# A change to a kernel

A Trainium2 kernel in raw Bass. Each change is traced through the code before it is run; then its result is given, and at the end why.

## The inputs

From the reference program:

~~~python
D_MODEL = 1024
BATCH = 1
SEQ = 1024
DEPTH = 2
CHUNK = 64
Q_BLOCK = 128
F32 = jnp.float32
HEAD_DIM = 64
N_HEADS_SB = 8
N_HEADS_FOX = 8
FORGET_BIAS = 3.0
N_HEADS_DSA = 16
DSA_LATENT = 192
DSA_ROPE = 64
DSA_KEY_DIM = DSA_ROPE + DSA_LATENT
DSA_V_HEAD = 64
IDX_HEADS = 16
IDX_DIM = 64
IDX_TOPK = 256
IDX_SCALE = (IDX_HEADS * IDX_DIM) ** -0.5
ROPE_THETA = 500000.0
D_FF = 2816
CONV_WIDTH = 3
LN_EPS = 1e-5
ALPHA = (2 * DEPTH) ** 0.25
BETA = (8 * DEPTH) ** -0.25
W_IN_AB = 3 * (N_HEADS_SB + N_HEADS_FOX) * HEAD_DIM + N_HEADS_FOX
W_IN_C = N_HEADS_DSA * DSA_KEY_DIM + DSA_ROPE + DSA_LATENT + IDX_HEADS * IDX_DIM + IDX_DIM + IDX_HEADS
kernel_name = 'hybrid_stickbreak_fox_dsa_convffn'
_drawn_inputs = setup_inputs
def setup_inputs(seed: int = 0) -> dict:
    key = jax.random.key(seed)
    ks = jax.random.split(key, 32)
    nrm = lambda k, shape, scale: jax.random.normal(k, shape, F32) * scale
    offsets = jax.random.randint(ks[1], (BATCH, 1), 0, 4096, dtype=jnp.int32)
    positions = (offsets + jnp.arange(SEQ, dtype=jnp.int32)[None, :]).astype(jnp.int32)
    inp = {'x': nrm(ks[0], (BATCH, SEQ, D_MODEL), 1.0), 'positions': positions}
    d_in = D_MODEL ** -0.5
    inp['l0_w_in'] = nrm(ks[2], (D_MODEL, W_IN_AB), d_in)
    inp['l0_b_f'] = FORGET_BIAS + nrm(ks[3], (N_HEADS_FOX,), 0.1)
    inp['l0_w_o'] = nrm(ks[4], (D_MODEL, D_MODEL), d_in * BETA)
    inp['l0_ln1_g'] = 1.0 + nrm(ks[5], (D_MODEL,), 0.02)
    inp['l0_ln1_b'] = nrm(ks[6], (D_MODEL,), 0.02)
    inp['l0_w_up'] = nrm(ks[7], (D_MODEL, 2 * D_FF), d_in)
    inp['l0_conv_w'] = nrm(ks[8], (CONV_WIDTH, D_FF), CONV_WIDTH ** -0.5)
    inp['l0_conv_b'] = nrm(ks[9], (D_FF,), 0.02)
    inp['l0_w_down'] = nrm(ks[10], (D_FF, D_MODEL), D_FF ** -0.5 * BETA)
    inp['l0_ln2_g'] = 1.0 + nrm(ks[11], (D_MODEL,), 0.02)
    inp['l0_ln2_b'] = nrm(ks[12], (D_MODEL,), 0.02)
    inp['l1_w_in'] = nrm(ks[13], (D_MODEL, W_IN_C), d_in)
    inp['l1_w_uv'] = nrm(ks[14], (N_HEADS_DSA, DSA_LATENT, DSA_V_HEAD), DSA_LATENT ** -0.5)
    inp['l1_w_o'] = nrm(ks[15], (N_HEADS_DSA * DSA_V_HEAD, D_MODEL), (N_HEADS_DSA * DSA_V_HEAD) ** -0.5 * BETA)
    inp['l1_ln1_g'] = 1.0 + nrm(ks[16], (D_MODEL,), 0.02)
    inp['l1_ln1_b'] = nrm(ks[17], (D_MODEL,), 0.02)
    inp['l1_w_up'] = nrm(ks[18], (D_MODEL, 2 * D_FF), d_in)
    inp['l1_conv_w'] = nrm(ks[19], (CONV_WIDTH, D_FF), CONV_WIDTH ** -0.5)
    inp['l1_conv_b'] = nrm(ks[20], (D_FF,), 0.02)
    inp['l1_w_down'] = nrm(ks[21], (D_FF, D_MODEL), D_FF ** -0.5 * BETA)
    inp['l1_ln2_g'] = 1.0 + nrm(ks[22], (D_MODEL,), 0.02)
    inp['l1_ln2_b'] = nrm(ks[23], (D_MODEL,), 0.02)
    return inp
def setup_inputs(seed=0):
    import zlib
    import numpy as np
    out = dict(_drawn_inputs(seed))
    spreads = {}
    factors = {'l0_b_f': 64.0,
     'l0_conv_b': 8.0,
     'l0_ln2_g': 2.688,
     'l1_ln1_g': 2.785,
     'l1_ln1_b': 2.782,
     'l1_conv_b': 8.0,
     'l1_ln2_g': 7.971,
     'l1_ln2_b': 8.211}
    for name, (base, spread) in spreads.items():
        noise = np.random.default_rng([zlib.crc32(name.encode()), seed]).standard_normal(out[name].shape)
        drawn = base * np.exp(spread * noise) if base else spread * noise
        out[name] = __import__('jax').numpy.asarray(drawn.astype(out[name].dtype))
    for name, factor in factors.items():
        out[name] = (out[name] * factor).astype(out[name].dtype)
    return out
~~~

## The kernel

This version passes the check below. Parts that the changes do not touch are left out, as marked.

~~~python
import numpy as np
from contextlib import ExitStack
import concourse.bass as bass
from concourse import mybir
F32 = mybir.dt.float32
BF16 = mybir.dt.bfloat16
I32 = mybir.dt.int32
ALU = mybir.AluOpType
ACT = mybir.ActivationFunctionType
AX = mybir.AxisListType
P = 128
D_MODEL = 1024
SEQ = 1024
DEPTH = 2
KT = D_MODEL // P
TB = SEQ // P
HALF = SEQ // 2
CHUNK = 64
HEAD_DIM = 64
N_SB = 8
N_FOX = 8
N_PAIRS = (N_SB + N_FOX) // 2
N_DSA = 16
LATENT = 192
ROPE = 64
# ... lines 26 to 29 left out
IDX_SCALE = float(IDX_HEADS * IDX_DIM) ** -0.5
SB_SCALE = float(HEAD_DIM) ** -0.5
DSA_SCALE = float(KEY_DIM) ** -0.5
THETA = 500000.0
D_FF = 2816
FT = D_FF // P
ALPHA = float((2 * DEPTH) ** 0.25)
LN_EPS = 1e-5
MASKED = -1e30
# ... lines 39 to 45 stand in the diff
def query_block(t):
    return TB - 1 - t % TB
# ... lines 48 to 50 left out
def since(first, n):
    return first + max(n, 0)
def before(pair, step, back):
    return (pair, step - back) if step >= back else (pair - 1, step - back + STEPS)
def trailing(pair, slot, kind, prev, lag, after_turn=None):
# ... lines 56 to 62 left out
def wait_if(eng, semaphore, value):
    if not isinstance(value, int) or value > 0:
        eng.wait_ge(semaphore, value)
def wait_apart(eng, always, *waits):
    values = [(s, v if isinstance(v, int) else eng.to_reg(v)) for s, v in waits]
    eng.wait_ge(*always)
    for s, v in values:
        wait_if(eng, s, v)
class Feed:
    def __init__(self, uses, used, dram, pieces, iters, counted=True):
        self.dram, self.pieces, self.iters = dram, pieces, iters
        self.base, self.used_base = dict(uses), dict(used)
        self.order, self.per_iter = [], {s: 0 for s in range(SLOTS)}
        for slot, _ in pieces:
            self.order.append(self.per_iter[slot])
            self.per_iter[slot] += 1
        for s in range(SLOTS):
            uses[s] += iters * self.per_iter[s]
            if counted:
                used[s] += iters * self.per_iter[s]
    def slot(self, n):
        return self.pieces[n][0]
    def use(self, n, i):
        slot = self.slot(n)
        return self.base[slot] + i * self.per_iter[slot] + self.order[n]
    def used(self, n, i):
        slot = self.slot(n)
        return self.used_base[slot] + i * self.per_iter[slot] + self.order[n]
def program(nc, t_in, out):
    with ExitStack() as ctx:
        start = (nc.sbuf_base + 63) // 64 * 64
        KB = 1024
# ... lines 95 to 107 left out
        def sem(name):
            layer_sems.append(nc.alloc_semaphore(name))
            return layer_sems[-1]
# ... lines 111 to 115 left out
        ident = keep("ident", [P, P], F32)
# ... lines 117 to 119 left out
        ln_mv = keep("ln_mv", [P, TB, 2], F32)
        ln_rstd = keep("ln_rstd", [P, TB], F32)
        ln_shift = keep("ln_shift", [P, TB], F32)
# ... lines 123 to 131 left out
        w_hi = [wroom(f"w_hi{s}", [P, KT * P], BF16) for s in range(SLOTS)]
        w_lo = [wroom(f"w_lo{s}", [P, KT * P], BF16) for s in range(SLOTS)]
        xt_hi = wroom("xt_hi", [P, KT, SEQ], BF16)
        xt_lo = wroom("xt_lo", [P, KT, SEQ], BF16)
        res_at = wroom.at
        x_res = wroom("x_res", [P, TB, D_MODEL], F32)
        arena = wroom.at
        ps = ctx.enter_context(nc.psum_tensor("ps", [P, 8, 512], F32))
        def banks(b):
            return ps[:, b:b + 2, :].rearrange("p a n -> p (a n)")
        w_loaded = [sem(f"w_loaded{s}") for s in range(SLOTS)]
        w_cast = [sem(f"w_cast{s}") for s in range(SLOTS)]
        w_split = [sem(f"w_split{s}") for s in range(SLOTS)]
        w_used = [sem(f"w_used{s}") for s in range(SLOTS)]
        layer_sems.clear()
        uses = {s: 0 for s in range(SLOTS)}
        used = {s: 0 for s in range(SLOTS)}
        feed_qkv = Feed(uses, used, lambda n, i: t_in["l0_qkv"][3 * i + n], [(0, 1024), (1, 1024), (2, 1024)],
                        N_PAIRS, counted=False)
# ... lines 151 to 174 stand in the diff
            sp.dma_start(w_stage[slot][:, 0:cols], feed.dram(n, i)).then_inc(w_loaded[slot], 16)
        def load_first(sp, feed):
            for n in range(len(feed.pieces)):
                if feed.order[n] == 0:
                    load_piece(sp, feed, n, 0)
        def load_rest(sp, feed):
            for n in range(len(feed.pieces)):
                if feed.order[n] > 0:
                    load_piece(sp, feed, n, 0)
            if feed.iters > 1:
                with sp.Fori(1, feed.iters) as i:
                    for n in range(len(feed.pieces)):
                        load_piece(sp, feed, n, i)
# ... lines 188 to 196 left out
        def split_first(pool, feed, ns=range(SLOTS)):
            for n in range(len(feed.pieces)):
                if feed.order[n] == 0 and feed.slot(n) in ns:
                    split_piece(pool, feed, n, 0)
# ... lines 201 to 208 left out
        def products(pe, feed, n, i, bank, act_hi, act_lo, k0, k1, first, last):
            slot = feed.slot(n)
            pe.wait_ge(w_split[slot], feed.use(n, i) + 1)
            for k in range(k0, k1):
                wh = w_hi[slot][:, (k - k0) * P:(k - k0 + 1) * P]
                wl = w_lo[slot][:, (k - k0) * P:(k - k0 + 1) * P]
                for m, (w, a) in enumerate(((wh, act_hi), (wh, act_lo), (wl, act_hi))):
                    for h in range(2):
                        mm = pe.matmul(ps[:, bank + h, :], w, a[:, k, h * HALF:(h + 1) * HALF],
# ... lines 218 to 238 stand in the diff
                wh, wl = w_hi[slot][:, k * P:(k + 1) * P], w_lo[slot][:, k * P:(k + 1) * P]
                for m, (w, a) in enumerate(((wh, xt_hi), (wh, xt_lo), (wl, xt_hi))):
                    mm = pe.matmul(ps[:, bank + h, :], w, a[:, k, h * HALF:(h + 1) * HALF],
                                   start=(k == 0 and m == 0), stop=(k == KT - 1 and m == 2))
            return mm
# ... lines 244 to 267 left out
        room = Room(arena)
# ... lines 269 to 392 left out
        room = Room(arena)
        mix_hi = room("mix_hi", [P, KT, SEQ], BF16)
        mix_lo = room("mix_lo", [P, KT, SEQ], BF16)
# ... lines 396 to 409 left out
        s_sfree = sem("score_bank_read")
# ... lines 411 to 415 left out
        s_pv, s_oh, s_ol = sem("pv_ready"), sem("mix_hi_written"), sem("mix_lo_written")
# ... lines 417 to 503 left out
            def turn(self, pe, pair, t, weights, ready, in_parts):
                pe.wait_ge(weights, ready)
                for n, j0, m in batch_list(t):
                    wait_if(pe, self.lo, BATCHES * pair + n - 1)
                    for j in range(m):
                        dst, cols = ps[:, 5 + n % 2, j * P:(j + 1) * P], slice((j0 + j) * P, (j0 + j + 1) * P)
                        if in_parts:
                            for a, part in enumerate(self.parts[t % 4]):
                                mm = pe.matmul(dst, part[:, cols], ident_b[:, :], start=(a == 0), stop=(a == 1))
                        else:
                            mm = pe.transpose(dst, self.prob[t % 4][:, cols], ident[:, :])
                    mm.then_inc(self.made, 1)
# ... lines 516 to 534 left out
        parts0 = [[sb(f"prob_{n}{b}", [P, SEQ], BF16, z_at[b] + 2 * KB * a) for a, n in enumerate(("hi", "lo"))]
                  for b in range(4)]
# ... lines 537 to 544 left out
        def pair_tensor(pe, pair, kind, prev, project):
            for slot in slots_of(kind, prev, 5):
# ... lines 547 to 573 left out
                for part, cuts in enumerate((((0, 3), (0, 1)), ((3, TB), (1, TB // 2)))):
# ... lines 575 to 581 left out
                    if part == 0:
                        pe.wait_ge(turning.lo, BATCHES * p + batches_through(4 * group + 3))
                        wait_if(pe, s_ol, 4 * p + group)
                    for j in range(*cuts[g]):
                        qs = max(0, j - 4) * P if g == 0 else j * P
                        ends = j == (TB, TB // 2)[g] - 1
                        for m, (v, pt) in enumerate(((v_hi, pt_hi), (v_lo, pt_hi), (v_hi, pt_lo))):
                            mm = pe.matmul(ps[hh * 64:hh * 64 + 64, 7, qs:512], v[:, j, hh * 64:hh * 64 + 64],
                                           pt[g][:, j, qs:512], start=(j == 0 and m == 0),
                                           stop=(ends and m == 2), skip_group_check=True)
# ... lines 592 to 599 stand in the diff
                if kind_then == "sb":
                    turning.turn(pe, p, t, s_wsb, STEPS * p + t + 1, False)
                elif kind_then == "fox":
                    turning.turn(pe, p, t, s_wfox, STEPS * (p - N_SB // 2) + t + 1, True)
# ... lines 604 to 828 left out
        def heads_vector(dve):
# ... lines 830 to 841 left out
                make_current_v(dve, hh, 0)
# ... lines 843 to 1024 stand in the diff
            conv = [room(f"conv{a}_{tag}", [P, SEQ], F32) for a in range(2)]
            conv_w = sb(f"conv_w_{tag}", [P, FT * 4], F32, 2560)
            assert keep.at <= 2560
            s_cw, s_zero = sem(f"{tag}_conv_w"), sem(f"{tag}_gate_pad")
            s_gt, s_cv, s_ge, s_hm, s_hh, s_hl = [sem(f"{tag}_{n}") for n in
                ("gate_copied", "conv_step", "gelu", "hidden", "hidden_hi", "hidden_lo")]
            def sync_program(sp):
                sp.dma_start(conv_w[:, :], conv_rows).then_inc(s_cw, 16)
                load_rest(sp, feed)
                load_first(sp, next_feed)
            def gpsimd_program(pool):
                for a in range(2):
                    pool.memset(gate[a][:, 0:2], 0.0).then_inc(s_zero, 1)
# ... lines 1038 to 1045 stand in the diff
                        products(pe, feed, 2 * a, i, 4 * a, xt_hi, xt_lo, 0, KT, True, True)
                        pe.wait_ge(s_hm, 2 * i - 1 + a)
                        products(pe, feed, 2 * a + 1, i, 4 * a + 2, xt_hi, xt_lo, 0, KT, True, True)
            def scalar_program(act):
                with act.Fori(0, feed.iters) as i:
                    for a in range(2):
                        act.wait_ge(w_used[2 * a], feed.used(2 * a, i) + 1)
                        act.wait_ge(s_cv, 3 * (2 * i))
                        act.activation(gate[a][:, 2:SEQ + 2], banks(4 * a), ACT.Copy).then_inc(s_gt, 1)
# ... lines 1055 to 1058 left out
            def vector_program(dve):
                dve.wait_ge(s_cw, 16)
                dve.wait_ge(s_zero, 2)
                with dve.Fori(0, feed.iters) as i:
                    for a in range(2):
# ... lines 1064 to 1068 left out
                        dve.tensor_scalar(conv[a][:, :], gate[a][:, 0:SEQ], tap(0), tap(3), ALU.mult,
                                          ALU.add).then_inc(s_cv, 1)
                        dve.wait_ge(s_cv, 3 * m + 1)
                        dve.scalar_tensor_tensor(conv[a][:, :], gate[a][:, 1:SEQ + 1], tap(1), conv[a][:, :],
                                                 ALU.mult, ALU.add).then_inc(s_cv, 1)
                        dve.wait_ge(s_cv, 3 * m + 2)
                        dve.scalar_tensor_tensor(conv[a][:, :], gate[a][:, 2:SEQ + 2], tap(2), conv[a][:, :],
                                                 ALU.mult, ALU.add).then_inc(s_cv, 1)
                        dve.wait_ge(s_ge, m + 1)
                        dve.wait_ge(w_used[2 * a + 1], feed.used(2 * a + 1, i) + 1)
                        dve.tensor_tensor(conv[a][:, :], conv[a][:, :], banks(4 * a + 2), ALU.mult).then_inc(s_hm, 1)
                        dve.wait_ge(s_hh, m + 1)
# ... lines 1081 to 1096 stand in the diff
        picky = [i for i in range(TB) if (i + 1) * P > TOPK]
        sc_at = {i: at_of[i] - at_of[picky[0]] for i in picky}
        room = Room(arena)
# ... lines 1100 to 1136 left out
        def index_sync(sp):
            for t, tab in ((0, rope_i), (2, rope_q)):
                for c in range(2):
                    rows = P if t == 0 else ROPE
                    sp.dma_start(tab[c][0:rows, :], tables[t + c][0:rows, :]).then_inc(s_tl5, 16)
# ... lines 1142 to 1145 left out
        def index_gpsimd(pool):
            split_rest(pool, feed_small)
# ... lines 1148 to 1169 stand in the diff
                    pe.wait_ge(s_f5, 4 * i + r)
                    if r == 2:
# ... lines 1172 to 1294 left out
        room = Room(after_score)
# ... lines 1296 to 1409 left out
        room = Room(arena + 8 * KB + 2 * TB * LATENT * 2 + (sum(span) * 2 + 31) // 32 * 32)
# ... lines 1411 to 1420 left out
        t_qk, t_mx, t_nm, t_ex, t_ri, t_w = [sem(n) for n in
            ("lat_scores", "lat_masked_max", "lat_neg_max", "lat_exp", "lat_inverse", "lat_weights")]
# ... lines 1423 to 1458 left out
        s_up, s_uph, s_upl = sem("up_projected"), sem("up_hi_written"), sem("up_lo_written")
# ... lines 1460 to 1465 left out
        def latent_tensor(pe, pair, kind, prev):
            for slot in slots_of(kind, prev, 7):
# ... lines 1468 to 1483 left out
                for part, cuts in enumerate((((0, 2), (0, 1)), ((2, 4), (1, 2)), ((4, TB), (2, TB // 2)))):
# ... lines 1485 to 1495 left out
                    for ct, parts in enumerate((((val_hi, low_cols, 0), (val_hi, low_cols, 1),
# ... lines 1497 to 1499 left out
                        if part == 0 and ct == 1:
                            wait_if(pe, s_upl, 4 * p + group)
                        for j in range(*cuts[g]):
                            qs = max(0, j - 4) * P if g == 0 else j * P
                            ends = j == (TB, TB // 2)[g] - 1
                            for m, (v, cols, hi_or_lo) in enumerate(parts):
                                mm = pe.matmul(dst[0:cols.stop - cols.start, qs:512], v[:, j, cols],
                                               pt7[g][:, hi_or_lo, j, qs:512], start=(j == 0 and m == 0),
                                               stop=(ends and m == len(parts) - 1), skip_group_check=True)
# ... lines 1509 to 1516 stand in the diff
                found = group_in(slot, 5, pair, kind, prev)
# ... lines 1518 to 1639 left out
        def attend_tensor(pe):
            pe.wait_ge(s_cp, 4 * feed_q.iters)
# ... lines 1642 to 1644 left out
        def attend_vector(dve):
            dve.wait_ge(s_ql, 4 * feed_q.iters)
            dve.wait_ge(s_hide, 2 * TB - len(picky))
            all_latent_pairs(dve, latent_vector)
        up1, up1_sems = feed_forward_up("up1", feed_up1, t_in["l1_conv"], feed_down1)
        run_phases(
# ... lines 1651 to 1661 stand in the diff
def rotary_order():
    return np.array(list(range(0, 8)) + list(range(16, 40)) + list(range(8, 16)) + list(range(40, 64)))
def rope_row_constants():
    rows = np.zeros((P, 4), np.float32)
# ... lines 1666 to 1675 left out
def kernel(**inputs):
# ... lines 1677 to 1687 left out
    s = tiles(w[:, :3072])
# ... lines 1689 to 1695 stand in the diff
    c3 = c2 + IDX_HEADS * IDX_DIM
# ... lines 1697 to 1704 left out
    d["l1_v128"] = tiles(lat[:, :P])[0]
    d["l1_v64w"] = tiles(np.concatenate([lat[:, P:], w[:, c4:]], 1), 80)[0]
    uv = np.zeros((2, P, N_DSA, 64), np.float32)
# ... lines 1708 to 1720 stand in the diff
    nc = bacc.Bacc("TRN2", target_bir_lowering=False, num_devices=1)
    arrays, t_in = {}, {}
    for name, v in d.items():
        arrays[f"in_{name}"] = v
        t_in[name] = nc.dram_tensor(f"in_{name}", v.shape, mybir.dt.from_np(v.dtype), kind="ExternalInput").ap()
# ... lines 1726 to 1729 left out
~~~

## The check

Each version is built for the chip and then run in the instruction-level simulator with its race detector on. The run must end, and the outputs must be finite and agree with the reference within bounds. A version can fail by a data race, a semaphore race, a deadlock, NaN or inf, wrong values, a read of memory that it has not written, or a refusal by the build. The simulator fills memory that was never written with NaN and refuses most reads of bytes that still belong to an earlier tile.

## Change 1, to the kernel above

~~~diff
--- before.py
+++ after.py
@@ -39,7 +39,10 @@
 HIDDEN_SCORE = -1e38
 TAKEN_SCORE = -3e38
 SLOTS = 4
-DOWN_CUT = [(0, 6), (6, 12), (12, 17), (17, 22)]
+LATE_BLOCKS = list(range(TB // 2, TB))
+EARLY_BLOCKS = list(range(TB // 2))
+BLOCKS = LATE_BLOCKS + EARLY_BLOCKS
+GROUP = TB // 2
 STEPS = 16
 TURN_LAG = {"sb": 3, "fox": 4, "latent": 4}
 assert SEQ % P == 0 and D_FF % P == 0 and N_DSA == 2 * N_PAIRS
@@ -151,24 +154,21 @@
         def strips(name, per_body, iters):
             return Feed(uses, used, lambda n, i: t_in[name][per_body * i + n],
                         [(n, KT * P) for n in range(per_body)], iters)
-        def down(name):
-            def dram(n, i):
-                a, b = DOWN_CUT[n % 4]
-                return t_in[name][2 * i + n // 4][:, a * P:b * P]
-            return Feed(uses, used, dram,
-                        [(n % 4, (DOWN_CUT[n % 4][1] - DOWN_CUT[n % 4][0]) * P) for n in range(8)], KT // 2)
-        feed_o0 = strips("l0_o", 4, 2)
+        def row_tiles(name, tiles):
+            return Feed(uses, used, lambda n, i: t_in[name][n % tiles],
+                        [(n % SLOTS, D_MODEL) for n in range(2 * tiles)], 1)
+        feed_o0 = row_tiles("l0_o", KT)
         feed_up0 = strips("l0_up", 4, FT // 2)
-        feed_down0 = down("l0_down")
+        feed_down0 = row_tiles("l0_down", FT)
         small_cols = [1024, 1024, 1024, 1024, KT * 80]
         small_names = ["l1_kidx", "l1_klat0", "l1_klat1", "l1_v128", "l1_v64w"]
         feed_small = Feed(uses, used, lambda n, i: t_in[small_names[n]],
                           [(s, c) for s, c in zip([0, 1, 2, 3, 0], small_cols)], 1)
         feed_qidx = strips("l1_qidx", 4, 2)
         feed_q = strips("l1_q", 4, 8)
-        feed_o1 = strips("l1_o", 4, 2)
+        feed_o1 = row_tiles("l1_o", KT)
         feed_up1 = strips("l1_up", 4, FT // 2)
-        feed_down1 = down("l1_down")
+        feed_down1 = row_tiles("l1_down", FT)
         def load_piece(sp, feed, n, i):
             slot, cols = feed.pieces[n]
             sp.wait_ge(w_split[slot], feed.use(n, i))
@@ -218,21 +218,24 @@
                                        start=(first and k == k0 and m == 0),
                                        stop=(last and k == k1 - 1 and m == 2))
             mm.then_inc(w_used[slot], 1)
-        def product_tile(pe, feed, act_hi, act_lo, k):
-            slot = feed.slot(0)
-            wh, wl = w_hi[slot][:, k * P:(k + 1) * P], w_lo[slot][:, k * P:(k + 1) * P]
-            for m, (w, a) in enumerate(((wh, act_hi), (wh, act_lo), (wl, act_hi))):
+        def row_product(pe, feed, n, bank, act_hi, act_lo, b, k, tiles):
+            slot = feed.slot(n)
+            rows = slice(b * P, (b + 1) * P)
+            for m, (a, w) in enumerate(((act_hi, w_hi), (act_hi, w_lo), (act_lo, w_hi))):
                 for h in range(2):
-                    mm = pe.matmul(ps[:, h, :], w, a[:, k, h * HALF:(h + 1) * HALF],
-                                   start=(k == 0 and m == 0), stop=(k == KT - 1 and m == 2))
+                    mm = pe.matmul(ps[:, bank + h, :], a[:, k, rows], w[slot][:, h * HALF:(h + 1) * HALF],
+                                   start=(k == 0 and m == 0), stop=(k == tiles - 1 and m == 2))
             return mm
-        def start_product(pe, slot, feed, act_hi, act_lo, tiles_ready, banks_read):
-            if 1 <= slot < KT:
-                if slot == 1:
-                    pe.wait_ge(w_split[feed.slot(0)], feed.use(0, 0) + 1)
+        def opening_product(pe, slot, first_slot, feed, act_hi, act_lo, tiles_ready, banks_read):
+            unit = slot - first_slot
+            if 0 <= unit < 2 * SLOTS:
+                n, j = unit // 2, unit % 2
+                if unit == 0:
                     pe.wait_ge(*tiles_ready)
                     pe.wait_ge(*banks_read)
-                product_tile(pe, feed, act_hi, act_lo, slot - 1)
+                if j == 0:
+                    pe.wait_ge(w_split[feed.slot(n)], feed.use(n, 0) + 1)
+                row_product(pe, feed, n, 2 * j, act_hi, act_lo, LATE_BLOCKS[j], n, KT)
         def product_part(pe, feed, n, h, ks):
             slot, bank = feed.slot(n), 2 * n
             for k in ks:
@@ -592,8 +595,8 @@
                     if part == 1:
                         mm.then_inc(s_pv, 1)
                 if not kind:
-                    start_product(pe, slot, feed_o0, mix_hi, mix_lo, (s_ol, 4 * (N_PAIRS - 1)),
-                                  (s_sfree, STEPS * N_PAIRS))
+                    opening_product(pe, slot, 1, feed_o0, mix_hi, mix_lo, (s_ol, 4 * (N_PAIRS - 1)),
+                                    (s_sfree, STEPS * N_PAIRS))
                 kind_then, p, t = trailing(pair, slot, kind, prev, None, 0)
                 if prev is None and kind_then and t == 0:
                     pe.wait_ge(s_pjl, 6)
@@ -843,182 +846,232 @@
             all_pairs(dve, pair_vector)
         opening = phase(start_sync, start_gpsimd, start_tensor, start_scalar, start_vector)
         heads = phase(heads_sync, heads_gpsimd, heads_tensor, heads_scalar, heads_vector)
-        def back_and_norm(tag, feed, act_hi, act_lo, cuts, names, free_at, next_feed, load_x=None, final=None,
-                          after=None, meanwhile=None, started=None):
-            pps = len(cuts)
-            body = len(feed.pieces) // pps
+        def back_and_norm(tag, feed, tiles, act_hi, act_lo, names, free_at, bank_of, next_feed, early, load_x=None,
+                          final=None, after=None, started=None):
             room = Room(free_at)
-            yt = [room(f"yt{b}_{tag}", [P, SEQ], F32) for b in range(2)]
-            ln_stats = room(f"ln_stats_{tag}", [P, TB, KT * 6], F32)
+            ln_stats = room(f"ln_stats_{tag}", [P, TB, 2 * 6], F32)
             g_rows = room(f"g_rows_{tag}", [P, D_MODEL], F32)
             b_rows = room(f"b_rows_{tag}", [P, D_MODEL], F32)
-            s_gb, s_x = sem(f"{tag}_gb_loaded"), sem(f"{tag}_x_loaded")
-            s_yt, s_yT, s_acc = sem(f"{tag}_yt_written"), sem(f"{tag}_yt_transposed"), sem(f"{tag}_accumulated")
-            s_st, s_mv, s_sd, s_rs = [sem(f"{tag}_{n}") for n in ("stats", "moments", "deviation", "rstd")]
-            s_n, s_g, s_b = sem(f"{tag}_normed"), sem(f"{tag}_scaled"), sem(f"{tag}_shifted")
-            s_bv = sem(f"{tag}_shifted_by_vector") if final is not None else None
+            s_gb = sem(f"{tag}_gb_loaded")
+            s_x = [sem(f"{tag}_x_loaded{g}") for g in range(2)]
+            s_blk, s_acc = sem(f"{tag}_block_done"), sem(f"{tag}_accumulated")
+            s_st, s_mv, s_ve, s_sd, s_rs = [sem(f"{tag}_{n}") for n in
+                ("stats", "moments", "variance", "deviation", "rstd")]
+            s_g, s_b = sem(f"{tag}_scaled"), sem(f"{tag}_shifted")
             s_nt, s_nh, s_nl = sem(f"{tag}_norm_transposed"), sem(f"{tag}_norm_hi"), sem(f"{tag}_norm_lo")
             s_out = sem(f"{tag}_stored")
-            def col_slice(strip):
-                return bass.ds(strip * P, P)
+            tail = tiles - SLOTS
+            def block_done(eng, g, j):
+                n = g * tiles + tiles - 1
+                if j < GROUP - 1:
+                    eng.wait_ge(s_blk, (GROUP - 1) * g + j + 1)
+                else:
+                    eng.wait_ge(w_used[feed.slot(n)], feed.used(n, 0) + 1)
+            def turn_banks(i):
+                if i < GROUP:
+                    bank = bank_of[1 if i == 2 else 0]
+                    return bank, bank + 1
+                return (bank_of[0], bank_of[1]) if i % 2 == 0 else (bank_of[2], bank_of[3])
+            def turned_views(i):
+                lo_bank, hi_bank = turn_banks(i)
+                cols = slice(BLOCKS[i] * P, (BLOCKS[i] + 1) * P)
+                for h, bank in enumerate((lo_bank, hi_bank)):
+                    ks = slice(4 * h, 4 * h + 4)
+                    yield xt_hi[:, ks, cols], xt_lo[:, ks, cols], ps[:, bank, :].rearrange("p (k n) -> p k n", k=4)
             def sync_program(sp):
                 if started:
                     sp.wait_ge(*started)
-                if load_x is not None:
-                    sp.dma_start(x_res[:, :, :], load_x).then_inc(s_x, 16)
-                load_rest(sp, feed)
+                for n in range(SLOTS, 2 * SLOTS):
+                    load_piece(sp, feed, n, 0)
+                    if load_x is not None:
+                        b = BLOCKS[n - SLOTS]
+                        sp.dma_start(x_res[:, b, :], load_x[:, b, :]).then_inc(s_x[0], 16)
                 if after:
                     sp.wait_ge(after["hidden_lo"], FT)
                 sp.dma_start(g_rows[:, :], names[0]).then_inc(s_gb, 16)
                 sp.dma_start(b_rows[:, :], names[1]).then_inc(s_gb, 16)
+                for n in range(2 * SLOTS, 2 * tiles):
+                    load_piece(sp, feed, n, 0)
+                    if load_x is not None and n < 3 * SLOTS:
+                        b = BLOCKS[n - SLOTS]
+                        sp.dma_start(x_res[:, b, :], load_x[:, b, :]).then_inc(s_x[1], 16)
                 if next_feed is not None:
                     load_first(sp, next_feed)
                 if final is not None:
-                    for b in range(TB):
-                        sp.wait_ge(s_bv if b % 2 else s_b, b // 2 + 1)
+                    for i, b in enumerate(BLOCKS):
+                        sp.wait_ge(s_b, i + 1)
                         sp.dma_start(final[b], x_res[:, b, :]).then_inc(s_out, 16)
                     sp.wait_ge(s_out, 16 * TB)
             def gpsimd_program(pool):
                 split_rest(pool, feed)
                 if next_feed is not None:
-                    split_first(pool, next_feed, (0, 1))
-                pool.wait_ge(s_gb, 32)
-                for b in range(0, TB, 1 if final is None else 2):
-                    pool.wait_ge(s_g, b + 1)
-                    pool.tensor_tensor(x_res[:, b, :], x_res[:, b, :], b_rows[:, :], ALU.add).then_inc(s_b, 1)
-                if next_feed is not None:
-                    split_first(pool, next_feed, (2, 3))
+                    split_first(pool, next_feed)
             def tensor_program(pe):
-                def turn(i, r):
-                    strip = body * i + r
-                    pe.wait_ge(s_yt, strip + 1)
-                    wait_if(pe, s_acc, 2 * (strip - 1))
-                    for b in range(TB):
-                        mm = pe.transpose(ps[:, 4 + 2 * (r % 2) + b // 4, b % 4 * P:(b % 4 + 1) * P],
-                                          yt[r % 2][:, b * P:(b + 1) * P], ident[:, :])
-                    mm.then_inc(s_yT, 1)
-                def strip_pair(i, first):
-                    for r in range(body):
-                        if not first or r >= 2:
-                            pe.wait_ge(s_yt, since(body * i, r - 1))
-                        for c, (a, b) in enumerate(cuts):
-                            if after and first and r == 0:
-                                pe.wait_ge(after["hidden_lo"], b)
-                                if c == 0:
-                                    pe.wait_ge(after["gate_copied"], FT - 1)
-                            if started and first and r == 0:
-                                pe.wait_ge(*started)
-                                product_tile(pe, feed, act_hi, act_lo, KT - 1).then_inc(w_used[feed.slot(0)], 1)
+                def tile(g, n, js):
+                    piece = g * tiles + n
+                    if js[0] == 0:
+                        pe.wait_ge(w_split[feed.slot(piece)], feed.use(piece, 0) + 1)
+                    for j in js:
+                        if after and g == 0 and n == 0:
+                            if j < 2:
+                                pe.wait_ge(after["gate_copied"], FT - 1 + j)
                             else:
-                                products(pe, feed, r * pps + c, i, 2 * (r % 2), act_hi, act_lo, a, b,
-                                         c == 0, c == pps - 1)
-                        if r:
-                            turn(i, r - 1)
-                    turn(i, body - 1)
-                strip_pair(0, True)
-                with pe.Fori(1, feed.iters) as i:
-                    strip_pair(i, False)
-                if final is None:
-                    for b in range(TB):
-                        pe.wait_ge(s_b, b + 1)
-                        pe.wait_ge(s_nl, max(2 * (b - 1), 0))
-                        for k in range(KT):
-                            mm = pe.transpose(ps[:, 4 + 2 * (b % 2) + k // 4, k % 4 * P:(k % 4 + 1) * P],
-                                              x_res[:, b, k * P:(k + 1) * P], ident[:, :])
-                        mm.then_inc(s_nt, 1)
-                        if meanwhile:
-                            meanwhile(pe, b, s_nl)
-                    if not meanwhile:
-                        pe.wait_ge(s_nl, 2 * TB)
+                                pe.wait_ge(after["up_read"], FT - 3 + j)
+                        if after and g == 0 and j == 0:
+                            pe.wait_ge(after["hidden_lo"], n + 1)
+                        if g == 1 and n == 0:
+                            pe.wait_ge(s_acc, j + 1)
+                        mm = row_product(pe, feed, piece, bank_of[j], act_hi, act_lo, BLOCKS[GROUP * g + j], n, tiles)
+                        if j == GROUP - 1:
+                            mm.then_inc(w_used[feed.slot(piece)], 1)
+                        elif n == tiles - 1:
+                            mm.then_inc(s_blk, 1)
+                def turn(i):
+                    pe.wait_ge(s_b, i + 1)
+                    if i == 0:
+                        pe.wait_ge(s_acc, GROUP + 1)
+                    elif i == 2:
+                        pe.wait_ge(s_acc, GROUP + 2)
+                    elif i == GROUP + 1:
+                        pe.wait_ge(s_acc, 2 * GROUP)
+                    freed = {1: 1, 2: 0, 3: 2, 4: 4, 5: 0, 6: 5, 7: 6}.get(i, 0)
+                    if freed:
+                        pe.wait_ge(s_nl, 2 * freed)
+                    for k in range(KT):
+                        mm = pe.transpose(ps[:, turn_banks(i)[k // 4], k % 4 * P:(k % 4 + 1) * P],
+                                          x_res[:, BLOCKS[i], k * P:(k + 1) * P], ident[:, :])
+                    mm.then_inc(s_nt, 1)
+                if started:
+                    pe.wait_ge(*started)
+                else:
+                    for n in range(SLOTS):
+                        tile(0, n, (0, 1))
+                for n in range(SLOTS):
+                    tile(0, n, (2, 3))
+                for n in range(SLOTS, tiles):
+                    tile(0, n, range(GROUP))
+                for n in range(tail):
+                    tile(1, n, range(GROUP))
+                for j in range(GROUP):
+                    for n in range(tail, tiles):
+                        tile(1, n, (j,))
+                        if early and n == tail + 1 and j in (1, 2):
+                            turn(2 * (j - 1))
+                    if early and j in (1, 2):
+                        turn(2 * j - 1)
+                if not early:
+                    return
+                def unit(n, h, ks):
+                    early(pe, n, h, ks)
+                for n in range(4):
+                    if n == 0:
+                        pe.wait_ge(s_nl, 2 * GROUP)
+                    pe.wait_ge(s_acc, GROUP + 1 + bank_of.index(2 * n))
+                    unit(n, 1, range(0, 4))
+                    if n == 3:
+                        turn(GROUP + 2)
+                    unit(n, 1, range(4, KT))
+                    if n in (1, 2):
+                        turn(GROUP + n - 1)
+                turn(GROUP + 3)
+                pe.wait_ge(s_nl, 2 * TB)
+                for n in range(4):
+                    unit(n, 0, range(KT))
             def scalar_program(act):
-                with act.Fori(0, feed.iters) as i:
-                    for r in range(body):
-                        n = r * pps + pps - 1
-                        act.wait_ge(w_used[feed.slot(n)], feed.used(n, i) + 1)
-                        act.wait_ge(s_yT, since(body * i, r - 1))
-                        act.activation(yt[r % 2][:, :], banks(2 * (r % 2)), ACT.Copy).then_inc(s_yt, 1)
-                act.wait_ge(s_mv, TB + 1)
-                act.activation(ln_rstd[:, :], ln_rstd[:, :], ACT.Sqrt).then_inc(s_sd, 1)
-                act.wait_ge(s_rs, 2)
-                def norm(b):
-                    act.activation(x_res[:, b, :], x_res[:, b, :], ACT.Identity, scale=ln_rstd[:, b:b + 1],
-                                   bias=ln_shift[:, b:b + 1]).then_inc(s_n, 1)
-                ahead = 3 if final is None else TB
-                for b in range(ahead):
-                    norm(b)
-                if final is None:
-                    for b in range(TB):
-                        act.wait_ge(s_nt, b + 1)
-                        if b + ahead < TB:
-                            norm(b + ahead)
-                        for h in range(2):
-                            act.activation(xt_hi[:, 4 * h:4 * h + 4, b * P:(b + 1) * P],
-                                           ps[:, 4 + 2 * (b % 2) + h, :].rearrange("p (k n) -> p k n", k=4),
-                                           ACT.Copy).then_inc(s_nh, 1)
+                def deviation(i):
+                    cell = ln_rstd[:, BLOCKS[i]:BLOCKS[i] + 1]
+                    act.wait_ge(s_ve, i + 1)
+                    act.activation(cell, cell, ACT.Sqrt).then_inc(s_sd, 1)
+                def highs(i):
+                    act.wait_ge(s_nt, i + 1)
+                    for hi, _, src in turned_views(i):
+                        act.activation(hi, src, ACT.Copy).then_inc(s_nh, 1)
+                for i in range(GROUP):
+                    deviation(i)
+                if not early:
+                    for i in range(GROUP, TB):
+                        deviation(i)
+                    return
+                deviation(GROUP)
+                highs(0)
+                deviation(GROUP + 1)
+                highs(1)
+                highs(2)
+                deviation(GROUP + 2)
+                highs(3)
+                deviation(GROUP + 3)
+                for i in range(GROUP, TB):
+                    highs(i)
             def vector_program(dve):
-                if load_x is not None:
-                    dve.wait_ge(s_x, 16)
-                with dve.Fori(0, feed.iters) as i:
-                    for r in range(body):
-                        dve.wait_ge(s_yT, body * i + r + 1)
-                        for h in range(2):
-                            cell = x_res[:, 4 * h:4 * h + 4, col_slice(body * i + r)]
-                            dve.scalar_tensor_tensor(
-                                cell, cell, ALPHA,
-                                ps[:, 4 + 2 * (r % 2) + h, :].rearrange("p (b n) -> p b n", b=4),
-                                ALU.mult, ALU.add).then_inc(s_acc, 1)
-                        wait_apart(dve, (s_acc, 2), (s_acc, 2 * (body * i + r + 1)))
-                        for b in range(TB):
-                            dve.bn_stats(ln_stats[:, b, bass.ds(6 * (body * i + r), 6)],
-                                         x_res[:, b, col_slice(body * i + r)]).then_inc(s_st, 1)
-                dve.wait_ge(s_st, TB * KT)
-                for b in range(TB):
+                def accumulate(i):
+                    g, j, b = i // GROUP, i % GROUP, BLOCKS[i]
+                    block_done(dve, g, j)
+                    if load_x is not None:
+                        dve.wait_ge(s_x[g], 16 * GROUP)
+                    dve.scalar_tensor_tensor(x_res[:, b, :], x_res[:, b, :], ALPHA, banks(bank_of[j]), ALU.mult,
+                                             ALU.add).then_inc(s_acc, 1)
+                    dve.wait_ge(s_acc, i + 1)
+                    for h in range(2):
+                        dve.bn_stats(ln_stats[:, b, 6 * h:6 * h + 6],
+                                     x_res[:, b, h * HALF:(h + 1) * HALF]).then_inc(s_st, 1)
+                    dve.wait_ge(s_st, 2 * i + 2)
                     dve.bn_aggr(ln_mv[:, b, :], ln_stats[:, b, :]).then_inc(s_mv, 1)
-                dve.wait_ge(s_mv, TB)
-                dve.tensor_scalar(ln_rstd[:, :], ln_mv[:, :, 1], LN_EPS, None, ALU.add).then_inc(s_mv, 1)
-                dve.wait_ge(s_sd, 1)
-                dve.reciprocal(ln_rstd[:, :], ln_rstd[:, :]).then_inc(s_rs, 1)
-                dve.wait_ge(s_rs, 1)
-                dve.scalar_tensor_tensor(ln_shift[:, :], ln_mv[:, :, 0], -1.0, ln_rstd[:, :], ALU.mult,
-                                         ALU.mult).then_inc(s_rs, 1)
-                dve.wait_ge(s_gb, 32)
-                def lows(b):
-                    for h in range(2):
-                        dve.wait_ge(s_nh, 2 * b + h + 1)
-                        dve.tensor_tensor(xt_lo[:, 4 * h:4 * h + 4, b * P:(b + 1) * P],
-                                          ps[:, 4 + 2 * (b % 2) + h, :].rearrange("p (k n) -> p k n", k=4),
-                                          xt_hi[:, 4 * h:4 * h + 4, b * P:(b + 1) * P],
-                                          ALU.subtract).then_inc(s_nl, 1)
-                for b in range(TB):
-                    dve.wait_ge(s_n, b + 1)
-                    dve.tensor_tensor(x_res[:, b, :], x_res[:, b, :], g_rows[:, :], ALU.mult).then_inc(s_g, 1)
-                    if final is not None and b % 2:
-                        dve.wait_ge(s_g, b + 1)
-                        dve.tensor_tensor(x_res[:, b, :], x_res[:, b, :], b_rows[:, :], ALU.add).then_inc(s_bv, 1)
-                    if final is None and b >= 2:
-                        lows(b - 2)
-                if final is None:
-                    lows(TB - 2)
-                    lows(TB - 1)
+                    dve.wait_ge(s_mv, i + 1)
+                    dve.tensor_scalar(ln_rstd[:, b:b + 1], ln_mv[:, b, 1:2], LN_EPS, None, ALU.add).then_inc(s_ve, 1)
+                def normalize(i):
+                    b = BLOCKS[i]
+                    if i == 0:
+                        dve.wait_ge(s_gb, 32)
+                    dve.scalar_tensor_tensor(x_res[:, b, :], x_res[:, b, :], ln_mv[:, b, 0:1], g_rows[:, :],
+                                             ALU.subtract, ALU.mult).then_inc(s_g, 1)
+                    dve.wait_ge(s_sd, i + 1)
+                    dve.reciprocal(ln_rstd[:, b:b + 1], ln_rstd[:, b:b + 1]).then_inc(s_rs, 1)
+                    dve.wait_ge(s_g, i + 1)
+                    dve.wait_ge(s_rs, i + 1)
+                    dve.scalar_tensor_tensor(x_res[:, b, :], x_res[:, b, :], ln_rstd[:, b:b + 1], b_rows[:, :],
+                                             ALU.mult, ALU.add).then_inc(s_b, 1)
+                def lows(i):
+                    for h, (hi, lo, src) in enumerate(turned_views(i)):
+                        dve.wait_ge(s_nh, 2 * i + h + 1)
+                        dve.tensor_tensor(lo, src, hi, ALU.subtract).then_inc(s_nl, 1)
+                for i in range(GROUP):
+                    accumulate(i)
+                for i in range(GROUP):
+                    normalize(i)
+                if not early:
+                    for i in range(GROUP, TB):
+                        accumulate(i)
+                        normalize(i)
+                    return
+                accumulate(GROUP)
+                lows(0)
+                accumulate(GROUP + 1)
+                lows(1)
+                lows(2)
+                accumulate(GROUP + 2)
+                lows(3)
+                normalize(GROUP)
+                accumulate(GROUP + 3)
+                normalize(GROUP + 1)
+                lows(GROUP)
+                normalize(GROUP + 2)
+                lows(GROUP + 1)
+                normalize(GROUP + 3)
+                lows(GROUP + 2)
+                lows(GROUP + 3)
             return phase(sync_program, gpsimd_program, tensor_program, scalar_program, vector_program)
         hroom = Room(arena)
         hid_hi = hroom("hid_hi", [P, FT, SEQ], BF16)
         hid_lo = hroom("hid_lo", [P, FT, SEQ], BF16)
         after_hid = hroom.at
         def early_strips(feed):
-            parts = {4: (0, range(0, 4)), 5: (0, range(4, 8)), 6: (1, range(0, 4)), 7: (1, range(4, 8))}
-            def meanwhile(pe, b, norm_lo):
-                if b in parts:
-                    n, ks = parts[b]
-                    if ks[0] == 0:
-                        pe.wait_ge(w_split[feed.slot(n)], feed.use(n, 0) + 1)
-                    pe.wait_ge(norm_lo, TB)
-                    product_part(pe, feed, n, 0, ks)
-                if b == TB - 1:
-                    pe.wait_ge(norm_lo, 2 * TB)
-                    for n in range(2):
-                        product_part(pe, feed, n, 1, range(KT)).then_inc(w_used[feed.slot(n)], 1)
-            return meanwhile
+            def unit(pe, n, h, ks):
+                if h == 1 and ks[0] == 0:
+                    pe.wait_ge(w_split[feed.slot(n)], feed.use(n, 0) + 1)
+                mm = product_part(pe, feed, n, h, ks)
+                if h == 0 and ks[-1] == KT - 1:
+                    mm.then_inc(w_used[feed.slot(n)], 1)
+            return unit
         def feed_forward_up(tag, feed, conv_rows, next_feed):
             room = Room(after_hid)
             gate = [room(f"gate{a}_{tag}", [P, SEQ + 2], F32) for a in range(2)]
@@ -1038,8 +1091,6 @@
                 split_rest(pool, feed)
                 split_first(pool, next_feed)
             def tensor_program(pe):
-                products(pe, feed, 2, 0, 4, xt_hi, xt_lo, 0, KT, True, True)
-                products(pe, feed, 3, 0, 6, xt_hi, xt_lo, 0, KT, True, True)
                 with pe.Fori(1, feed.iters) as i:
                     for a in range(2):
                         pe.wait_ge(s_gt, 2 * i - 1 + a)
@@ -1081,16 +1132,36 @@
                         dve.tensor_tensor(hid_lo[:, m, :], conv[a][:, :], hid_hi[:, m, :],
                                           ALU.subtract).then_inc(s_hl, 1)
             programs = phase(sync_program, gpsimd_program, tensor_program, scalar_program, vector_program)
-            return programs, dict(hidden_lo=s_hl, gate_copied=s_gt)
+            return programs, dict(hidden_lo=s_hl, gate_copied=s_gt, up_read=s_hm)
+        def v_blocks(pe, feed, n, cols, bank, blocks):
+            slot = feed.slot(n)
+            for b in blocks:
+                for k in range(KT):
+                    for m, (a, w) in enumerate(((xt_hi, w_hi), (xt_lo, w_hi), (xt_hi, w_lo))):
+                        mm = pe.matmul(ps[:, bank + b // 4, b % 4 * cols:(b % 4 + 1) * cols],
+                                       a[:, k, b * P:(b + 1) * P], w[slot][:, k * cols:(k + 1) * cols],
+                                       start=(k == 0 and m == 0), stop=(k == KT - 1 and m == 2))
+            return mm
+        def early_small(feed):
+            def unit(pe, n, h, ks):
+                if h == 1 and ks[0] == 0:
+                    pe.wait_ge(w_split[feed.slot(n)], feed.use(n, 0) + 1)
+                if n < 3:
+                    mm = product_part(pe, feed, n, h, ks)
+                else:
+                    mm = v_blocks(pe, feed, n, P, 6, [4 * h + k // 2 for k in ks if k % 2 == 0])
+                if h == 0 and ks[-1] == KT - 1:
+                    mm.then_inc(w_used[feed.slot(n)], 1)
+            return unit
         up0, up0_sems = feed_forward_up("up0", feed_up0, t_in["l0_conv"], feed_down0)
         run_phases(
             opening, heads,
-            back_and_norm("o0", feed_o0, mix_hi, mix_lo, [(0, KT)], (t_in["l0_ln1_g"], t_in["l0_ln1_b"]),
-                          arena + 32 * KB, feed_up0, load_x=t_in["x"], meanwhile=early_strips(feed_up0),
+            back_and_norm("o0", feed_o0, KT, mix_hi, mix_lo, (t_in["l0_ln1_g"], t_in["l0_ln1_b"]),
+                          arena + 32 * KB, (0, 2, 4, 6), feed_up0, early_strips(feed_up0), load_x=t_in["x"],
                           started=(s_ol, 4 * N_PAIRS)),
             up0,
-            back_and_norm("dn0", feed_down0, hid_hi, hid_lo, DOWN_CUT, (t_in["l0_ln2_g"], t_in["l0_ln2_b"]),
-                          after_hid, feed_small, after=up0_sems))
+            back_and_norm("dn0", feed_down0, FT, hid_hi, hid_lo, (t_in["l0_ln2_g"], t_in["l0_ln2_b"]),
+                          after_hid, (0, 4, 2, 6), feed_small, early_small(feed_small), after=up0_sems))
         clear_sems()
         span = [(i + 1) * P for i in range(TB)]
         at_of = [sum(span[:i]) for i in range(TB)]
@@ -1148,22 +1219,10 @@
             split_first(pool, feed_qidx)
             split_rest(pool, feed_qidx)
             split_first(pool, feed_q)
-        def v_strip(pe, n, cols, bank):
-            slot = feed_small.slot(n)
-            pe.wait_ge(w_split[slot], feed_small.use(n, 0) + 1)
-            for b in range(TB):
-                for k in range(KT):
-                    for m, (a, w) in enumerate(((xt_hi, w_hi), (xt_lo, w_hi), (xt_hi, w_lo))):
-                        mm = pe.matmul(ps[:, bank + b // 4, b % 4 * cols:(b % 4 + 1) * cols],
-                                       a[:, k, b * P:(b + 1) * P], w[slot][:, k * cols:(k + 1) * cols],
-                                       start=(k == 0 and m == 0), stop=(k == KT - 1 and m == 2))
-            mm.then_inc(w_used[slot], 1)
         def index_tensor(pe):
-            for n in range(3):
-                products(pe, feed_small, n, 0, 2 * n, xt_hi, xt_lo, 0, KT, True, True)
-            v_strip(pe, 3, P, 6)
+            pe.wait_ge(w_split[feed_small.slot(4)], feed_small.use(4, 0) + 1)
             pe.wait_ge(s_f5, 1)
-            v_strip(pe, 4, 80, 0)
+            v_blocks(pe, feed_small, 4, 80, 0, range(TB)).then_inc(w_used[feed_small.slot(4)], 1)
             pe.wait_ge(s_f5, 3)
             with pe.Fori(0, feed_qidx.iters) as i:
                 for r in range(4):
@@ -1509,8 +1568,8 @@
                     if part == 2:
                         mm.then_inc(t_pv, 1)
                 if not kind:
-                    start_product(pe, slot, feed_o1, xt_hi, xt_lo, (s_upl, 4 * (N_PAIRS - 1)),
-                                  (t_mx, STEPS * N_PAIRS))
+                    opening_product(pe, slot, 2, feed_o1, xt_hi, xt_lo, (s_upl, 4 * (N_PAIRS - 1)),
+                                    (t_mx, STEPS * N_PAIRS))
                 turned, p, t = trailing(pair, slot, kind, prev, None, 0)
                 if turned:
                     turn_parts(pe, p, t)
@@ -1651,11 +1710,11 @@
             phase(index_sync, index_gpsimd, index_tensor, index_scalar, index_vector),
             phase(topk_sync, topk_gpsimd, topk_tensor, topk_scalar, topk_vector),
             phase(attend_sync, attend_gpsimd, attend_tensor, attend_scalar, attend_vector),
-            back_and_norm("o1", feed_o1, xt_hi, xt_lo, [(0, KT)], (t_in["l1_ln1_g"], t_in["l1_ln1_b"]),
-                          arena, feed_up1, meanwhile=early_strips(feed_up1), started=(s_upl, 4 * N_PAIRS)),
+            back_and_norm("o1", feed_o1, KT, xt_hi, xt_lo, (t_in["l1_ln1_g"], t_in["l1_ln1_b"]),
+                          arena, (0, 2, 4, 6), feed_up1, early_strips(feed_up1), started=(s_upl, 4 * N_PAIRS)),
             up1,
-            back_and_norm("dn1", feed_down1, hid_hi, hid_lo, DOWN_CUT, (t_in["l1_ln2_g"], t_in["l1_ln2_b"]),
-                          after_hid, None, final=out, after=up1_sems))
+            back_and_norm("dn1", feed_down1, FT, hid_hi, hid_lo, (t_in["l1_ln2_g"], t_in["l1_ln2_b"]),
+                          after_hid, (0, 4, 2, 6), None, None, final=out, after=up1_sems))
 def tiles(w, cols=P):
     k, n = w.shape
     return np.ascontiguousarray(w.reshape(k // P, P, n // cols, cols).transpose(2, 1, 0, 3).reshape(n // cols, P, -1))
@@ -1689,7 +1748,7 @@
     d["l0_qkv"] = c(s.reshape(2, 3, 4, P, -1).transpose(0, 2, 1, 3, 4).reshape(24, P, -1))
     d["l0_wf"] = c(w[:, 3072:].reshape(KT, P, 8).transpose(1, 0, 2))
     d["l0_bf"] = c(a["l0_b_f"].reshape(8, 1))
-    d["l0_o"] = tiles(a["l0_w_o"])
+    d["l0_o"] = c(a["l0_w_o"].reshape(KT, P, D_MODEL))
     w = a["l1_w_in"]
     c0 = N_DSA * KEY_DIM
     c2 = c0 + ROPE + LATENT
@@ -1708,13 +1767,13 @@
     wuv = a["l1_w_uv"].transpose(1, 0, 2)
     uv[0], uv[1, :64], uv[1, 64:] = wuv[:P], wuv[P:], wuv[P:]
     d["l1_uv"] = c(uv.transpose(1, 0, 2, 3))
-    d["l1_o"] = tiles(a["l1_w_o"])
+    d["l1_o"] = c(a["l1_w_o"].reshape(KT, P, D_MODEL))
     for n in range(2):
         up = tiles(a[f"l{n}_w_up"])
         d[f"l{n}_up"] = c(up.reshape(2, FT, P, -1).transpose(1, 0, 2, 3).reshape(2 * FT, P, -1))
         conv = np.concatenate([a[f"l{n}_conv_w"], a[f"l{n}_conv_b"][None]])
         d[f"l{n}_conv"] = c(conv.reshape(4, FT, P).transpose(2, 1, 0).reshape(P, -1))
-        d[f"l{n}_down"] = tiles(a[f"l{n}_w_down"])
+        d[f"l{n}_down"] = c(a[f"l{n}_w_down"].reshape(FT, P, D_MODEL))
         for m in (1, 2):
             for q in "gb":
                 d[f"l{n}_ln{m}_{q}"] = c(np.broadcast_to(a[f"l{n}_ln{m}_{q}"], (P, D_MODEL)))
~~~

### Trace

1. Hunks in order.
   - Constants: `DOWN_CUT` goes; `LATE_BLOCKS` [4..7], `EARLY_BLOCKS` [0..3], `BLOCKS`, `GROUP` = 4.
   - Feeds: o and down become `row_tiles`, 2*tiles pieces, slot n % 4, dram n % tiles, iters 1.
   - `row_product` and `opening_product` replace the tile and start helpers; banks 0 to 3.
   - Heads: call at first slot 1.
   - `back_and_norm` rewritten: `yt` gone; semaphores `s_blk`, `s_ve`, two `s_x`.
   - `early_strips` gives a `unit` over four pieces.
   - Up: two leading products removed; `up_read=s_hm` exported.
   - `v_blocks`, `early_small` added; phase calls changed.
   - Index: four strips removed.
   - Latent: first slot 2; later calls likewise.
   - Host: o and down reshaped to rows.

2. Operands. `row_product` uses stationary `a[:, k, rows]` [128,128] and moving `w[slot][:, h*HALF:...]` [128,512], both bf16; output is tokens by 512 in one bank. Weights `reshape(KT, P, D_MODEL)` give row k*128+p, matching tile k. The m terms are hi·hi, hi·lo, lo·hi. Start falls at k=0, m=0 and stop at k=tiles-1, m=2. Legal, and the layout agrees.

3. Opening. Slots 1 to 8 (heads) make units 0 to 7: n=0..3, j=0,1, banks 0,1 and 2,3, blocks 4 and 5. `tile(0, n, (2, 3))` then does blocks 6, 7 in banks 4..7 after `pe.wait_ge(*started)`. Does slot 8, or 9 for latent, exist in the drain? `slots_of` is left out; the old helper needed only slot 7. Are banks 2,3 idle then? `(s_sfree, STEPS * N_PAIRS)` = 128 covers every score step; the score banks are left out. Heads turning and pv print 5, 6 and 7. The split of pieces 1 to 3 lies in left-out heads code, but the old `split_rest` skipped order 0, so they were split before; only their timing is unseen. These stay residual doubts.

4. Weight slots, tiles=22. Group 0 is pieces 0..21, group 1 is 22..43. Tail pieces 40..43 sit in slots 0..3, all distinct, so holding all four through j=0..3 is possible; their predecessors 36..39 finish in `tile(1, n, range(GROUP))`. `w_used` rises once per piece, at j=3. For `(2, 3)` no `w_split` wait is made, but the `(0, 1)` visit or the opening made it. For tiles=8, tail=4 and pieces 12..15 likewise. Counts close.

5. `s_blk`. Group 0 increments j=0,1,2 at n=tiles-1 (1..3); group 1 gives 4..6. `block_done` waits 3g+j+1, and j=3 waits `w_used` of the last piece. The increments ride the last matmul, and matmuls complete in order. Group 1 n=0 waits `s_acc` ≥ j+1 before overwriting that bank pair. No early overwrite.

6. Turns in group 1. Does the cross-engine order cycle? PE: j=0 tiles; j=1 two tiles; `turn(0)` needs `s_b` 1 and `s_acc` 5. Vector: accumulate 0..3, normalize 0..3, accumulate(4) (`s_blk` 4, already raised), so `s_acc` 5 arrives. `lows(0)` needs `highs(0)`, after `deviation(4)`, which needs `s_ve` 5: given. `turn(1)` needs `s_nl` 2; `turn(2)` needs `s_acc` 6, from accumulate(5) after `lows(0)`; its `s_blk` 5 precedes `turn(1)`. `turn(3)` needs `s_nl` 4, from `lows(1)`. Scalar does `deviation(6)` after `highs(2)`; vector does accumulate(6) after `lows(2)`. accumulate(7) follows `lows(3)`; `deviation(7)` follows `highs(3)`. No cycle.

7. Late turns and units, layout (0,2,4,6). unit 0 writes bank 1 after `s_nl` 8 and `s_acc` 5; turn 3 was the last user of bank 1. unit 1 writes bank 3 at `s_acc` 6, and turn 2's banks 2,3 are covered by `s_nl` 8. turn 4 uses banks 0,2, both drained. unit 2 bank 5 waits 7, unit 3 bank 7 waits 8. turn 5 uses banks 4,6 after `s_acc` 8. turn 6 reuses 0,2 at `s_nl` 10; turn 7 reuses 4,6 at 12. The h=0 units use even banks after 16.
   Layout (0,4,2,6): turn 2 is in 4,5, turn 4 in 0,4, turn 5 in 2,6. `bank_of.index(2)` = 2, so unit 1 waits 7; unit 2 waits 6. All were preceded by the drain they need. The Trainium skill's PSUM page treats two engines in one bank and quadrant as a collision even at disjoint bytes; these waits keep whole banks apart.

8. Vector side late: accumulate(7), normalize(5), `lows(4)`, normalize(6), `lows(5)`, normalize(7). turn 5 needs `s_b` 6, before `lows(4)`; turn 6 needs `s_b` 7 and `s_nl` 10, after `lows(4)`; turn 7 needs 8 and 12. Vector never waits on a turn that waits on a later vector step.

9. o1 reads and writes `xt_hi`. Would `highs(0)` clobber an operand? It writes block 4's columns; only group 0, j=0 reads them, complete before accumulate(0). Group 1 reads columns 0..511, rewritten only by highs 4 to 7, after PE has issued all tiles and `s_acc` shows those blocks done. The h=1 units read columns 512.. after `s_nl` 8. The late-first order protects this.

10. dn0 entry. Banks 0 and 4 hold gates: waits on `gate_copied` 21, 22. Banks 2 and 6 hold ups: `up_read` 21, 22. `s_gt` and `s_hm` each reach 22 with a=0 at 21, so each wait names its bank. `hidden_lo` ≥ n+1 covers tile n for all j.

11. Normalize arithmetic: (x−mean)·g, then ·rstd + b, equal to the old result. Same-engine reads are fenced: `s_acc`, `s_st` 2i+2, `s_mv`, `s_g`, `s_rs`. The Trainium skill's VectorE page says DRAIN alone would not make these safe; each has its wait. bn_stats takes 512 elements twice, equal counts.

12. Memory. `yt` left, so rooms shrink; `g_rows` begins at +384 bytes. In dn it overlays gate buffers; `sp.wait_ge(after["hidden_lo"], FT)` orders its DMA behind their readers. In o phases SP waits `started`. `x_res` DMAs count 64 per group and vector waits all 64, so partial DMA counts cannot mislead. Pool no longer touches `x_res`; its next memset of `gate` follows `w_used` of the last pieces, behind `started`.

13. Up and index. Early units wait `w_split`, then increment `w_used` once per piece at h=0; pieces 0..3 land in banks 0,2,4,6, as gate/up expect, and the loop from 1 waits `s_gt` 1. `early_small` n=3: h=1 gives blocks 4,5 then 6,7 in bank 7; h=0 gives 0..3 in bank 6; sequential groups in one bank lose nothing. Piece 4 keeps its `s_f5` 1 wait. `w_used` is excluded from `layer_sems` by `layer_sems.clear()`, so counts persist past `clear_sems()`. dn1 with `early` None skips turns; deviations 0..7 and `s_b` 1..8 match the stores.

14. Weighing: no printed line yields a fault. The riskiest new access is the opening product into banks 2,3 while heads drain, closed by the `s_sfree` 128 wait as far as printed; next the o1 overwrite of `xt_hi`, closed by block order and `s_acc`. The drain's slot count and split timing remain unseen. A pass is forecast.

Verdict before the run: it passes the check (chance of passing: 82 in 100).

### Result

The version passed the check. It also gave the right result on a Trainium2 chip.

## Why change 1 passed

A near version failed with a semaphore race:

~~~text
SemaphoreRace: DVE (I-10039) waits for semaphore $172 o0_x_loaded >= 64, which can be met by SP (I-214) (incremented it to 64) and also by SP (I-228) (incremented it to 128): on hardware the wait may pass after either.
~~~

From that version to this one:

~~~diff
--- before.py
+++ after.py
@@ -853,5 +853,6 @@
             g_rows = room(f"g_rows_{tag}", [P, D_MODEL], F32)
             b_rows = room(f"b_rows_{tag}", [P, D_MODEL], F32)
-            s_gb, s_x = sem(f"{tag}_gb_loaded"), sem(f"{tag}_x_loaded")
+            s_gb = sem(f"{tag}_gb_loaded")
+            s_x = [sem(f"{tag}_x_loaded{g}") for g in range(2)]
             s_blk, s_acc = sem(f"{tag}_block_done"), sem(f"{tag}_accumulated")
             s_st, s_mv, s_ve, s_sd, s_rs = [sem(f"{tag}_{n}") for n in
@@ -869,5 +870,6 @@
             def turn_banks(i):
                 if i < GROUP:
-                    return bank_of[i % 2], bank_of[i % 2] + 1
+                    bank = bank_of[1 if i == 2 else 0]
+                    return bank, bank + 1
                 return (bank_of[0], bank_of[1]) if i % 2 == 0 else (bank_of[2], bank_of[3])
             def turned_views(i):
@@ -884,5 +886,5 @@
                     if load_x is not None:
                         b = BLOCKS[n - SLOTS]
-                        sp.dma_start(x_res[:, b, :], load_x[:, b, :]).then_inc(s_x, 16)
+                        sp.dma_start(x_res[:, b, :], load_x[:, b, :]).then_inc(s_x[0], 16)
                 if after:
                     sp.wait_ge(after["hidden_lo"], FT)
@@ -893,5 +895,5 @@
                     if load_x is not None and n < 3 * SLOTS:
                         b = BLOCKS[n - SLOTS]
-                        sp.dma_start(x_res[:, b, :], load_x[:, b, :]).then_inc(s_x, 16)
+                        sp.dma_start(x_res[:, b, :], load_x[:, b, :]).then_inc(s_x[1], 16)
                 if next_feed is not None:
                     load_first(sp, next_feed)
@@ -1006,5 +1008,5 @@
                     block_done(dve, g, j)
                     if load_x is not None:
-                        dve.wait_ge(s_x, 16 * (i + 1))
+                        dve.wait_ge(s_x[g], 16 * GROUP)
                     dve.scalar_tensor_tensor(x_res[:, b, :], x_res[:, b, :], ALPHA, banks(bank_of[j]), ALU.mult,
                                              ALU.add).then_inc(s_acc, 1)
~~~

The rewrite replaces one load of `x_res` by eight block DMAs, and the vector engine must know which blocks have landed. Here `s_x` is two semaphores. Four DMAs raise `s_x[0]` and four raise `s_x[1]`, each by 16, and `dve.wait_ge(s_x[g], 16 * GROUP)` waits for 64. That is the total each semaphore ever reaches in the phase, so the wait passes only when all four DMAs of the group have landed.

The near version put all eight on one `s_x`, final count 128, and waited `16 * (i + 1)`. For the wait `>= 64` that is i = 3. The message says it can be met by SP (I-214), which brought the count to 64, and by SP (I-228), which brought it to 128. The DMA page gives the rule: engines finish independently, so with two DMAs in flight on one semaphore a later DMA's early increments can fill an earlier one's count. The accumulate could then read a block of `x_res` not yet loaded.

The same diff also changes `turn_banks`; the message does not concern it. In this version turn 0 takes the first bank pair behind `s_acc` 5, and turn 2 the second behind `s_acc` 6.

The trace in hindsight. The forecast was right. On the fault in the message, step 12 has the point: "vector waits all 64, so partial DMA counts cannot mislead" is what the near version's wait on `s_x` lacked.

Step 7 says "turn 3 was the last user of bank 1" for unit 0. With `bank_of` (0,2,4,6), `turn_banks(3)` gives bank 0, so turn 3 uses 0 and 1; that holds. Its "turn 2 in 4,5", "turn 4 in 0,4" and "turn 5 in 2,6" for (0,4,2,6) also recount.

Steps 3 and 14 rested on left-out lines: the drain's slot count, the score banks and the split timing. The passing run settles these for the simulator, and the chip run gave the right result.

To carry over. When one DMA is split into several that share a semaphore, check that each wait asks for the full count of every DMA on it that is ordered neither after the wait nor after the increments the wait counts, or that separate groups have separate semaphores.
